# A change to a kernel

A Trainium2 kernel in Tile. Each change is traced through the code before it is run; then its result is given, and at the end why.

## The inputs

From the reference program:

~~~python
D_MODEL = 1024
BATCH = 1
SEQ = 512
DEPTH = 1
N_META = 16
BLOCK = 128
LEAD_PAD = BLOCK - N_META
SB_HEAD_DIM = 64
SB_WIDTH = D_MODEL // 2
SB_HEADS = SB_WIDTH // SB_HEAD_DIM
HG_HEAD_DIM = 128
HG_WIDTH = D_MODEL - SB_WIDTH
HG_HEADS = HG_WIDTH // HG_HEAD_DIM
MIX_WIDTH = SB_WIDTH + HG_WIDTH
IN_SPLITS = [SB_WIDTH, SB_WIDTH, SB_WIDTH, HG_WIDTH, HG_WIDTH, HG_WIDTH, HG_WIDTH]
IN_PROJ_WIDTH = sum(IN_SPLITS)
N_GROUPS = 4
EXPERTS_PER_GROUP = 8
N_EXPERTS = N_GROUPS * EXPERTS_PER_GROUP
TOP_K_IN_GROUP = 2
EXPERT_FF = D_MODEL // 2
MOE_BLOCK = 128
EPS = 1e-6
CHUNK = 64
CONV_CH = D_MODEL
CONV_K = 31
D_INNER = 2 * D_MODEL
HEAD_DIM = 64
N_HEADS = D_INNER // HEAD_DIM
N_GROUPS_2 = 8
HEADS_PER_GROUP = N_HEADS // N_GROUPS_2
D_STATE = 128
SSM_CONV_K = 4
XBC_CH = D_INNER + 2 * N_GROUPS_2 * D_STATE
FFN_HIDDEN = ((8 * D_MODEL // 3 + 255) // 256) * 256
RMS_EPS = 1e-6
LN_EPS = 1e-5
OFF_Z = 2 * CONV_CH
OFF_XBC = OFF_Z + D_INNER
OFF_DT = OFF_XBC + XBC_CH
def setup_inputs(seed=0):
    out = dict(first_inputs(seed))
    for name, value in second_inputs(seed + 1).items():
        if name != "x":
            out[name + "_2"] = value
    return out
def setup_inputs(seed=0):
    import zlib
    import numpy as np
    out = dict(_drawn_inputs(seed))
    spreads = {}
    factors = {'b_router_group': 2.891,
     'b_router_expert': 4.405,
     'gate_b_2': 8.0,
     'glu_b_2': 5.987,
     'conv_dw_b_2': 3.212,
     'conv_ln_b_2': 6.348,
     'conv_pw_b_2': 3.91,
     'ssm_conv_b_2': 2.851}
    for name, (base, spread) in spreads.items():
        noise = np.random.default_rng([zlib.crc32(name.encode()), seed]).standard_normal(out[name].shape)
        drawn = base * np.exp(spread * noise) if base else spread * noise
        out[name] = jnp.asarray(drawn.astype(out[name].dtype))
    for name, factor in factors.items():
        out[name] = (out[name] * factor).astype(out[name].dtype)
    return out
~~~

## The kernel

This version passes the check below. Parts that the changes do not touch are left out, as marked.

~~~python
from contextlib import ExitStack, contextmanager, nullcontext
import concourse.bass as bass
import concourse.tile as tile
from concourse import mybir
from concourse._compat import with_exitstack
F32 = mybir.dt.float32
F32R = mybir.dt.float32r
BF16 = mybir.dt.bfloat16
I32 = mybir.dt.int32
U8 = mybir.dt.uint8
AF = mybir.ActivationFunctionType
OP = mybir.AluOpType
AX = mybir.AxisListType
PSUM = bass.MemoryType.PSUM
# ... lines 15 to 93 left out
def gemm_feat(g, ws, xh, xl, evac):
    for c in range(2 * len(ws)):
        wh, wl = split(g, ws[c // 2][:, :, (c % 2) * P:(c % 2 + 1) * P], (KD, P))
        ps = g.psum.tile([P, 512], F32, name="psg", tag="t4", bufs=5)
# ... lines 98 to 100 left out
def to_feat(g, x, gain, xh, xl, xf=None):
    nc = g.nc
    for k in range(KD):
        ps = g.psum.tile([P, 512], F32, name="pst", tag="g")
# ... lines 105 to 133 left out
def gemm_krow(g, src, nk, rowlen, xget, out_feat, evac, banks, tail=0, first=0, more=None, steps=False, kx=3):
# ... lines 135 to 137 left out
    for tag in banks:
        if tag[0] == "2":
            t = g.psum.tile([P, 2, 512], F32, name="acc" + tag, tag=tag[1:], bufs=3)
            acc += [t[:, 0], t[:, 1]]
        else:
            acc.append(g.psum.tile([P, 512], F32, name="acc" + tag, tag=tag))
# ... lines 144 to 197 left out
def gemm_tok4(g, ws, xh, xl, evac):
    ps = [g.psum.tile([P, 512], F32, name="pst4", tag="t4", bufs=5) for _ in range(NT)]
# ... lines 200 to 208 left out
def phase1(g, I, dbg):
# ... lines 210 to 225 left out
    psg = ps_st.enter_context(tc.tile_pool(name="ps1g", bufs=2, space=PSUM, side="right"))
    pst_st = ExitStack()
    g.psum = Tags(g=[psg], ho=[psg], t4=[pst_st.enter_context(tc.tile_pool(name="ps1", bufs=1, space=PSUM))])
# ... lines 229 to 256 left out
    for n in range(2):
        ps = g.psum.tile([P, 4, P], F32, name="pgn", tag="g")
# ... lines 259 to 262 left out
    for c in range(NT):
# ... lines 264 to 266 left out
        for i in range(2):
            ps = g.psum.tile([P, 4, P], F32, name="pst", tag="t4", bufs=5)
# ... lines 269 to 279 left out
    ps = g.psum.tile([P, 512], F32, name="psv", tag="g")
# ... lines 281 to 289 left out
    ps = g.psum.tile([P, 512], F32, name="pst", tag="g")
# ... lines 291 to 355 left out
    def meta_tok(ws):
        ps = g.psum.tile([P, 512], F32, name="psm", tag="t4", bufs=5)
# ... lines 358 to 363 left out
        ps = g.psum.tile([P, 512], F32, name="psm", tag="t4", bufs=5)
# ... lines 365 to 398 left out
    def head_norm(ps, sq, ones, scale, gain, idx):
        nc.scalar.activation(sq, ps, AF.Square)
        pm = g.psum.tile([P, 512], F32, name="psn", tag="g")
# ... lines 402 to 405 left out
    def hg_heads(hh):
        H = []
        for h in hh:
            q = Ctx()
            q.hs, q.hq = slice(h * P, (h + 1) * P), mix[:, 4 + h]
            ps = g.psum.tile([P, 512], F32, name="psb", tag="g")
# ... lines 412 to 415 left out
            ps = g.psum.tile([P, 512], F32, name="psk", tag="g")
# ... lines 417 to 428 left out
        def level(q, b, lh, rh):
            pl = g.psum.tile([P, NT, P], F32, name="psl", tag="g")
# ... lines 431 to 445 left out
                nc.scalar.activation(dif, dif, AF.Abs)
                nc.scalar.activation(dif, dif, AF.Exp, scale=-1.0)
                nc.gpsimd.tensor_tensor(uv[:, :, :b], dv[:, :, :b], kv[:, :, :b], op=OP.mult)
                V.tensor_tensor(uv[:, :, b:], dv[:, :, b:], qv[:, :, b:], op=OP.mult)
                level(q, b, U, U)
        for q in H:
            dif = ht("dif", bufs=3)
            U = ht("U", bufs=3)
            dv = dif.rearrange("p (n b) -> p n b", b=8)
            bv = q.bc.rearrange("p (n b) -> p n b", b=8)
            V.tensor_tensor(dv, bv, bv[:, :, 3:4].to_broadcast([P, T // 8, 8]), op=OP.subtract)
            V.tensor_scalar(dif, dif, 80.0, -80.0, op0=OP.min, op1=OP.max)
            nc.scalar.activation(U, dif, AF.Exp, scale=-1.0)
            nc.scalar.activation(dif, dif, AF.Exp)
            nc.gpsimd.tensor_tensor(U, U, q.kt, op=OP.mult)
            V.tensor_tensor(dif, dif, q.hq, op=OP.mult)
            level(q, 0, U, dif)
        for h, q in zip(hh, H):
            ps = g.psum.tile([P, 3, P], F32, name="pss", tag="g")
            for c in range(3):
                nc.tensor.matmul(ps[:, c], trisl, logf[:, c, q.hs], start=True, stop=True)
            kd = ht("kd", (P, 3, P))
            nc.scalar.activation(kd, ps, AF.Exp)
            nc.gpsimd.tensor_tensor(kd, kd, kin[:, :3, q.hs], op=OP.mult)
            pv = g.psum.tile([P, NT, P], F32, name="pkv", tag="g")
            nc.tensor.matmul(pv[:, 3, :], kim[:, q.hs], ihm[:, q.hs], start=True, stop=True)
            for c in range(3):
                nc.tensor.matmul(pv[:, c, :], kd[:, c], ih[:, c, q.hs], start=True, stop=True)
            S = ht("S", (P, NT, P))
            V.tensor_copy(S[:, 0], pv[:, 3])
            for c in range(3):
                V.scalar_tensor_tensor(S[:, c + 1], S[:, c], q.eb[:, c:c + 1], pv[:, c], op0=OP.mult, op1=OP.add)
            o = g.psum.tile([P, 512], F32, name="oh", tag="ho", bufs=1)
            for c in range(NT):
                cs = slice(c * P, (c + 1) * P)
                nc.tensor.matmul(o[:, cs], ih[:, c, q.hs], q.sc[:, c], start=True, stop=False)
                nc.tensor.matmul(o[:, cs], S[:, c], q.qb[:, cs], start=False, stop=True)
            head_norm(o, ht("sq"), g.ones, 1.0 / P, vec[:, o_hg + h:o_hg + h + 1], 4 + h)
            nc.gpsimd.tensor_tensor(mix[:, 4 + h], mix[:, 4 + h], mix[:, h], op=OP.mult)
    def v_proj():
        w = w_rows(1024)
        gemm_tok4(g, w, xh, xl, lambda c, ps: V.tensor_copy(vt[:, c], ps))
        V.tensor_copy(vm, meta_tok(w))
    def k_proj():
        w = w_cols(512)
        gemm_feat(g, w, xh, xl, lambda c, ps: V.tensor_copy(kT[:, c], ps))
        ps = g.psum.tile([P, 4, 32], F32, name="psm", tag="t4", bufs=5)
        for c in range(4):
            for k in range(KD):
                nc.tensor.matmul(ps[:, c], w[c // 2][:, k, (c % 2) * P:(c % 2 + 1) * P], xmT[:, k],
                                 start=(k == 0), stop=(k == KD - 1))
        V.tensor_copy(kmT, ps)
    def q_proj():
        gemm_feat(g, w_cols(0), xh, xl, lambda c, ps: nc.scalar.activation(qT[:, c], ps, AF.Copy, scale=0.125))
    def softplus(z, out, tmp):
        nc.scalar.activation(tmp, z, AF.Abs)
        nc.scalar.activation(tmp, tmp, AF.Exp, scale=-1.0)
        nc.scalar.activation(tmp, tmp, AF.Ln, bias=1.0)
        V.scalar_tensor_tensor(out, z, 0.0, tmp, op0=OP.max, op1=OP.add)
    def sb_pair(hp):
        run = runs = None
        def parts(name, x, n):
            if n < 256:
                return (x,)
            pool = sp_ if name == "s" else sq_
            hi = pool.tile([P, 2, 512], F32R, name=name + "h", bufs=2)
            lo = pool.tile([P, 2, 512], F32R, name=name + "l", bufs=2)
            V.tensor_copy(hi[:, :, :n], x[:, :, :n])
            (V if name == "s" else nc.gpsimd).tensor_tensor(lo[:, :, :n], x[:, :, :n], hi[:, :, :n], op=OP.subtract)
            return hi, lo
        def minus(zz, name, xs, a, n, last):
            ms = {("tri", 1): ntri, ("tri", 2): ntr, ("ones", 1): nones, ("ones", 2): nor}
            for i, x in enumerate(xs):
                nc.tensor.matmul(zz, ms[name, len(xs)], x[:, a, :n], start=False,
                                 stop=(last and i == len(xs) - 1), skip_group_check=True)
        o = g.psum.tile([P, 512], F32, name="o", tag="o", bufs=1)
        for j in (3, 2, 1, 0):
            N = T - P * j
            z = g.psum.tile([P, 2, 512], F32, name="z", tag="z", bufs=3)
            for a in range(2):
                nc.tensor.matmul(z[:, a, :N], kT[64 * a:64 * a + 64, hp, P * j:P * j + P],
                                 qT[64 * a:64 * a + 64, hp, P * j:], start=True, stop=False,
                                 skip_group_check=True)
            if j == 3:
                nc.tensor.matmul(o, zb, zb[:, 0:1].to_broadcast([1, 512]), start=True, stop=False, skip_group_check=True)
            tmp = sp_.tile([P, 2, 512], F32, name="sbt", tag="sbt", bufs=2)
            spt = sp_.tile([P, 2, 512], F32, name="spt", tag="spt", bufs=4)
            softplus(z[:, :, :N], spt[:, :, :N], tmp[:, :, :N])
            dg = spt[:, :, :P]
            nc.gpsimd.affine_select(out=dg, in_=dg, pattern=[[0, 2], [1, P]], compare_op=OP.is_gt,
                                    fill=0.0, base=0, channel_multiplier=-1)
            sums = parts("s", spt, N)
            for a in range(2):
                minus(z[:, a, :N], "tri", sums, a, N, run is None)
                if run is not None:
                    minus(z[:, a, P:N], "ones", runs, a, N - P, True)
            wt = sq_.tile([P, 2, 512], F32, name="wt", tag="wt", bufs=2)
            nc.scalar.activation(wt[:, :, :N], z[:, :, :N], AF.Exp)
            dg = wt[:, :, :P]
            nc.gpsimd.affine_select(out=dg, in_=dg, pattern=[[0, 2], [1, P]], compare_op=OP.is_gt,
                                    fill=0.0, base=0, channel_multiplier=-1)
            if run is not None:
                nc.gpsimd.tensor_tensor(spt[:, :, P:N], spt[:, :, P:N], run[:, :, :N - P], op=OP.add)
            run, runs = spt, (sums if run is None else parts("r", spt, N))
            for a in range(2):
                h = 2 * hp + a
                nc.tensor.matmul(o[64 * a:64 * a + 64, P * j:], vt[:, j, 64 * h:64 * h + 64], wt[:, a, :N],
                                 start=False, stop=False, skip_group_check=True, tile_position=(0, 64 * a))
        zm = g.psum.tile([P, 512], F32, name="zm", tag="g")
        for a in range(2):
            nc.tensor.matmul(zm[32 * a:32 * a + 32, :], kmT[64 * a:64 * a + 64, hp, :],
                             qT[64 * a:64 * a + 64, hp, :], start=True, stop=False, skip_group_check=True,
                             tile_position=(64 * a, 32 * a))
        tmp, spm, wm = (sq_.tile([P, 512], F32, name=n) for n in ("mt", "spm", "wm"))
        softplus(zm[:64], spm[:64], tmp[:64])
        nc.tensor.matmul(zm[:64], ntri32[:64, :64], spm[:64], start=False, stop=False, skip_group_check=True)
        for a in range(2):
            for i, r in enumerate(runs):
                nc.tensor.matmul(zm[:64], nom[:, 32 - 32 * a:96 - 32 * a], r[:, a, :], start=False,
                                 stop=(a + i == 2), skip_group_check=True)
        nc.scalar.activation(wm[:64], zm[:64], AF.Exp)
        for a in range(2):
            h = 2 * hp + a
            nc.tensor.matmul(o[64 * a:64 * a + 64, :], vm[32 * a:32 * a + 32, 64 * h:64 * h + 64],
                             wm[32 * a:32 * a + 32, :], start=False, stop=True, skip_group_check=True,
                             tile_position=(32 * a, 64 * a))
        head_norm(o, sq_.tile([P, 512], F32, name="sq", bufs=2) if hp < 3 else kT[:, 3], b64, 1.0 / 64,
                  vec[:, o_sb + hp:o_sb + hp + 1], hp)
    pre = nc.scalar.preload_act_table_set("natural_log_exp_and_others")
    tc.keep_in_program_order(pre)
    with tc.issue_after(pre.ins):
        w = w_rows(2560)
        gemm_tok4(g, w, xh, xl, lambda c, ps: V.tensor_copy(ih[:, c], ps))
        V.tensor_copy(ihm, meta_tok(w)[:NMETA])
        nc.scalar.activation(logf, logf, AF.Ln)
        nc.scalar.activation(lfm, lfm, AF.Ln)
        ps = g.psum.tile([P, 512], F32, name="pss", tag="g")
        nc.tensor.matmul(ps[:NMETA], trisl[:NMETA, :NMETA], lfm, start=True, stop=True)
        nc.scalar.activation(lfm, ps[:NMETA], AF.Exp)
        nc.gpsimd.tensor_tensor(kim, kim, lfm, op=OP.mult)
        hg_heads((0, 1))
        k_proj()
        hg_heads((2, 3))
        q_proj()
        v_proj()
        xt_st.close()
        pst_st.close()
        a_st, b_st = ExitStack(), ExitStack()
        sp_ = b_st.enter_context(tc.tile_pool(name="sb", bufs=1, side="right"))
        ntr, nor = (sp_.tile([P, P], F32R, name=n) for n in ("ntr", "nor"))
        V.tensor_copy(ntr, ntri)
        V.tensor_copy(nor, nones)
        nom = sp_.tile([P, 96], F32R, name="nom")
        V.tensor_scalar(nom, nones[:, :96], 0.0, None, op0=OP.mult)
        V.tensor_copy(nom[:, 32:64], nones[:, :32])
        sq_ = b_st.enter_context(tc.tile_pool(name="sb2", bufs=1, side="right"))
        psz = a_st.enter_context(tc.tile_pool(name="ps1z", bufs=1, space=PSUM))
        ps_st.close()
        hg_st.close()
        pso = a_st.enter_context(tc.tile_pool(name="ps1o", bufs=1, space=PSUM, side="right"))
        g.psum = Tags(z=[psz, psz, pso], g=[psz], o=[pso])
        route_consts(g, I)
        p3_loads(g, I, kp)
        p3_params(g, g.psum)
        for hp in range(4):
            sb_pair(hp)
        b_st.close()
        k_st.close()
    if dbg is not None and "o_sbT" in dbg:
        for i in range(4):
            nc.sync.dma_start(dbg["o_sbT"][i * P:(i + 1) * P, :], mix[:, i])
            nc.sync.dma_start(dbg["o_hgT"][i * P:(i + 1) * P, :], mix[:, 4 + i])
    h = x
    g.rb = ExitStack()
    ringb = g.rb.enter_context(tc.tile_pool(name="ringb", bufs=NB))
    g.rp = g.rb.enter_context(tc.tile_pool(name="route", bufs=1))
    rt = route_tiles(g)
    mn_st = g.mn_st = ExitStack()
    mnp = mn_st.enter_context(tc.tile_pool(name="mnp", bufs=1))
    mnl = g.mnl = mnp.tile([P, NT, D], F32R, name="mnl")
    g.mnh = None
    w_st = ExitStack()
    g.split = w_st.enter_context(tc.tile_pool(name="split1", bufs=4, side="right"))
    g.kx = w_st.enter_context(tc.tile_pool(name="kx0", bufs=1, side="right"))
    got = {}
    def loads():
        for c in range(NT):
            nc.scalar.dma_start(x[:, c], dap(x_ap, c * P * D, [[D, P], [1, D]]))
        g.wr = g.kx.tile([P, KD, 36], F32, name="wr")
        nc.scalar.dma_start(g.wr[:, :, 0:4], dap(I["w_router_group"], 0, [[4, P], [4 * P, KD], [1, 4]]))
        nc.scalar.dma_start(g.wr[:, :, 4:36], dap(I["w_router_expert"], 0, [[32, P], [32 * P, KD], [1, 32]]))
        V.tensor_tensor(g.wr, g.wr, g.gcol[:, :, None].to_broadcast([P, KD, 36]), op=OP.mult)
    def evac(i, ps):
        got["ps", i] = ps
        if i == 0:
            loads()
        if i >= 6:
            yield from chunk(i // 2, (i % 2,), (ps,))
        elif i % 2:
            yield from chunk(i // 2, (0, 1), (got["ps", i - 1], ps))
    def chunk(c, ns, banks):
        if 0 in ns:
            got["ss"] = g.kx.tile([P, 4], F32, name="ss", tag="ss", bufs=4)
            got["pl"] = banks[0]
        ss, bank = got["ss"], got["pl"]
        pl = bank[:, :36]
        hT = {}
        for n, ps in zip(ns, banks):
            hv = h[:, c, 512 * n:512 * n + 512]
            V.tensor_add(hv, hv, ps)
        yield
        for n, ps in zip(ns, banks):
            for k in range(4):
                kk = 4 * n + k
                nc.tensor.transpose(ps[:, k * P:(k + 1) * P], h[:, c, kk * P:(kk + 1) * P], g.ident)
        for n, ps in zip(ns, banks):
            hT[n] = g.kx.tile([P, 4, P], F32, name="hT", bufs=3)
            V.tensor_copy(hT[n], ps.rearrange("p (k t) -> p k t", k=4))
            junk = g.kx.tile([P, 512], BF16, name="junk")
            nc.scalar.activation(junk, h[:, c, 512 * n:512 * n + 512], AF.Square, accum_out=ss[:, n:n + 1])
        if 1 in ns:
            rs = g.rsn[:, c:c + 1]
            V.tensor_add(ss[:, 2:3], ss[:, 0:1], ss[:, 1:2])
            nc.scalar.activation(ss[:, 3:4], ss[:, 2:3], AF.Ln, bias=g.eps, scale=1.0 / D)
            nc.scalar.activation(rs, ss[:, 3:4], AF.Exp, scale=-0.5)
        yield
        for n in ns:
            for k in range(4):
                nc.tensor.matmul(pl, hT[n][:, k], g.wr[:, 4 * n + k], start=(n + k == 0), stop=(n == 1 and k == 3))
        if 1 not in ns:
            return
        if 1 in ns:
            V.scalar_tensor_tensor(g.L[:, c], pl, rs, g.br, op0=OP.mult, op1=OP.add)
            if g.mnh is None:
                g.mnh = mixp.tile([P, NT, D], F32R, name="mnh", tag="mix")
            mnh = g.mnh
            nc.scalar.activation(mnh[:, c], h[:, c], AF.Copy, scale=rs)
            for n in range(2):
                v = slice(512 * n, 512 * n + 512)
                t = g.kx.tile([P, 512], F32, name="mnt")
                nc.scalar.activation(t, h[:, c, v], AF.Copy, scale=rs)
                nc.gpsimd.tensor_tensor(mnl[:, c, v], t, mnh[:, c, v], op=OP.subtract)
        choose(g, rt, c)
        if c == 0:
            yield
            yield
            yield
            places(g, rt, 0, bank)
        got[c] = bank
        if c < NT - 1:
            return
        got["pz"] = [g.psum.tile([P, 2, 2, 2 * P], F32, name="pz", tag="z", bufs=3) for _ in range(2)]
# ... lines 698 to 812 left out
def moe(g, I, h, dbg):
# ... lines 814 to 870 left out
    pp = ps2.enter_context(tc.tile_pool(name="ps2", bufs=1, space=PSUM))
# ... lines 872 to 934 left out
    def sums(c, n, ps, ohT, yh, yl):
# ... lines 936 to 939 left out
        nc.gpsimd.tensor_tensor(hp[:, c, ns], tt[:, c, ns], gpr[:, ns], op=OP.mult)
# ... lines 941 to 988 left out
    for p in range(NE // 2):
# ... lines 990 to 992 left out
        if p % 2 == 0:
            og2 = onehots(p // 2)
            xg = gather() if p else xg0
            if p == NE // 2 - 2:
                mn_st.close()
                hp = tt_st.enter_context(tc.tile_pool(name="hpp", bufs=1, side="right")).tile(
                    [P, NT, D], F32, name="hp")
# ... lines 1000 to 1043 left out
            ps = pp.tile([P, 512], F32, name="py", tag="y", bufs=2)
# ... lines 1045 to 1067 left out
    for c in range(NT):
# ... lines 1069 to 1078 left out
        for i in range(2):
            ps = pp.tile([P, 4, P], F32, name="pst", tag=("g", "y")[i], bufs=2)
            for k in range(4):
                nc.tensor.matmul(ps[:, k], hp[:, c, (4 * i + k) * P:(4 * i + k + 1) * P], dg, start=True, stop=True)
# ... lines 1083 to 1125 left out
def p3_params(g, pp):
    nc, V, cp, q = g.nc, g.nc.vector, g.const, g.p3
    def turn(name):
        ps = pp.tile([P, 512], F32, name="psv", tag="g")
        nc.tensor.transpose(ps[:, :P], q.raw[name], g.ident)
        o = cp.tile([P, P], F32, name=name)
        V.tensor_copy(o, ps[:, :P])
        return o
    q.tb, q.tg, q.tsc, q.tdw = turn("tb"), turn("tg"), turn("tsc"), [turn("tdw0"), turn("tdw1")]
    for t in q.tdw:
        V.tensor_scalar(t, t, 0.5, None, op0=OP.mult)
    q.half = cp.tile([P, P], F32, name="half")
    V.tensor_scalar(q.half, q.tb, 0.5, None, op0=OP.mult)
    q.halfg = cp.tile([P, P], F32, name="halfg")
    V.tensor_scalar(q.halfg, q.tg, 0.5, None, op0=OP.mult)
    V.tensor_scalar(q.dsk, q.dsk, 0.5, None, op0=OP.mult)
def phase3(g, I, h, out, dbg):
# ... lines 1143 to 1152 left out
    g.psum = pp = ps_st.enter_context(tc.tile_pool(name="ps3", bufs=2, space=PSUM))
# ... lines 1154 to 1583 left out
~~~

## The check

Each version is built for the chip and then run in the instruction-level simulator with its race detector on. The run must end, and the outputs must be finite and agree with the reference within bounds. A version can fail by a data race, a semaphore race, a deadlock, NaN or inf, wrong values, a read of memory that it has not written, or a refusal by the build. The simulator fills memory that was never written with NaN and refuses most reads of bytes that still belong to an earlier tile. Tile gives a tile its slot at its first write; tiles of one tag take their slots in the order in which the code first writes them, while other ready work may be reordered; a deadlock over slots is found when the kernel is built.

## Change 1, to the kernel above

~~~diff
--- before.py
+++ after.py
@@ -526,7 +526,7 @@
                 nc.tensor.matmul(z[:, a, :N], kT[64 * a:64 * a + 64, hp, P * j:P * j + P],
                                  qT[64 * a:64 * a + 64, hp, P * j:], start=True, stop=False,
                                  skip_group_check=True)
-            if j == 3:
+            if j == 2:
                 nc.tensor.matmul(o, zb, zb[:, 0:1].to_broadcast([1, 512]), start=True, stop=False, skip_group_check=True)
             tmp = sp_.tile([P, 2, 512], F32, name="sbt", tag="sbt", bufs=2)
             spt = sp_.tile([P, 2, 512], F32, name="spt", tag="spt", bufs=4)
~~~

### Trace

1. The diff has one hunk, in `sb_pair`: the guard `if j == 3:` becomes `if j == 2:`. It moves the matmul `nc.tensor.matmul(o, zb, zb[:, 0:1].to_broadcast([1, 512]), start=True, stop=False, ...)` from the first trip of `for j in (3, 2, 1, 0)` to the second. It touches the PSUM tile `o` (tag `o`, `bufs=1`, one bank, all 512 columns) and reads `zb`. No shape, tag, semaphore or operand changes.

2. Operand legality: `o` is [P, 512] F32, exactly 2 KiB per partition, and the operands are the ones used before, so the instruction form is the same. `zb` is defined in lines left out, but its definition precedes both trips. Space is untouched.

3. First trip, j = 3, N = 512 - 384 = 128. The z matmuls run with `start=True` into `z[:, a, :128]`. The zeroing matmul is now skipped. `softplus`, `parts` (which returns `(x,)` because 128 < 256), `minus` and the Exp into `wt` follow. Then `nc.tensor.matmul(o[64 * a:64 * a + 64, P * j:], vt[:, j, ...], wt[:, a, :N], start=False, ...)` writes columns 384:512 of partitions 0:64 and 64:128. This is now the first write of `o`, hence the point where `o` takes its slot.

4. Can that write sum onto something foreign? The Trainium skill on PSUM says that a matmul without first_mm adds where the bit is set and overwrites where it is clear, and that the bits belong to physical PSUM. For hp = 0 the `pso` bank comes from space used by the earlier pools; its exact bits depend on placement. For hp = 1 the single `o` slot held the previous `o`, whose 512 columns were all written by matmuls, so the bits are set there and the j = 3 product adds to the previous pair's output. Stale bytes are thus taken into an accumulation. Whether the simulator counts that accumulation as a refused read is not shown by the printed lines.

5. Second trip, j = 2, N = 256. After the two z matmuls, the moved matmul runs with `start=True` on the whole of `o`. Is it ordered after the j = 3 value matmuls? Both write columns 384:512 of the same tile, so the dependency is write after write; both are on TensorE, where the skill states that matmuls start and complete in program order. The sequence is therefore fixed: value of j = 3, then zero.

6. What does the zeroing do? It clears the bits of the bank on all four quadrants and overwrites 128 partitions by 512 columns with the product of zeros. The stale sum of step 4 vanishes, which rules out it reaching the output as NaN. The j = 3 product in columns 384:512 vanishes with it.

7. Is the j = 3 block added again? The j = 2 value matmul adds `vt[:, 2]` to columns 256:512, j = 1 adds `vt[:, 1]` to 128:512, j = 0 adds `vt[:, 0]` to 0:512. The meta part adds `vm` to all columns. None of them reads `vt[:, 3]`, so the lost block never returns.

8. Size of the loss: queries 384 to 511 lose every weighted value of keys 384 to 511 under the strict causal mask (`compare_op=OP.is_gt`). Query 511 loses its 127 nearest keys. `run` and `runs` still carry block 3's softplus sums, so the remaining weights stay discounted for a block whose values are gone. This holds for all four hp, thus all eight SB heads, in a quarter of the tokens. `head_norm(o, ...)` rescales the wrong vector but cannot recover its direction; the result enters `mix` and then the routing.

9. Could the moved first write form a slot cycle? The `o` slot of pair hp + 1 waits for the readers in `head_norm` of pair hp. Those need `zm`, `pm` and earlier value matmuls of pair hp, none of which needs the next `o`. No cycle follows. A second engine on the `o` bank appears only in `head_norm`, after the final writes, ordered by a read after write.

10. Forecast: the loss of block 3 in columns 384:512 is certain on every schedule and finite, so wrong values are the likely result. The rival is a refusal at the j = 3 accumulation onto an earlier tile's bytes, which would be met sooner if the simulator treats accumulation as such a read.

Verdict before the run: it gives wrong values (chance of passing: 2 in 100).

### Result

The version read memory that it had not written, or went out of bounds.

~~~text
RuntimeError: Attempt to read data for psum tensor o_1919 (id: 98) accessed memory that's potentially conflicting with
  - psn_1552 (line 39, id: 82)
~~~

## Trying a fix

Step 4 found it: `o_1919` (id 98) accumulates at j = 3 over bytes of `psn_1552` (id 82, line 39), the `head_norm` tile. A repair must put the j = 3 value products after the `start=True` zeroing, which step 6 shows would erase them, while leaving that zeroing at j = 2.

~~~diff
--- before.py
+++ after.py
@@ -529,4 +529,8 @@
             if j == 2:
                 nc.tensor.matmul(o, zb, zb[:, 0:1].to_broadcast([1, 512]), start=True, stop=False, skip_group_check=True)
+                for a in range(2):
+                    h = 2 * hp + a
+                    nc.tensor.matmul(o[64 * a:64 * a + 64, P * 3:], vt[:, 3, 64 * h:64 * h + 64], wt[:, a, :P],
+                                     start=False, stop=False, skip_group_check=True, tile_position=(0, 64 * a))
             tmp = sp_.tile([P, 2, 512], F32, name="sbt", tag="sbt", bufs=2)
             spt = sp_.tile([P, 2, 512], F32, name="spt", tag="spt", bufs=4)
@@ -548,5 +552,5 @@
                 nc.gpsimd.tensor_tensor(spt[:, :, P:N], spt[:, :, P:N], run[:, :, :N - P], op=OP.add)
             run, runs = spt, (sums if run is None else parts("r", spt, N))
-            for a in range(2):
+            for a in range(2 if j < 3 else 0):
                 h = 2 * hp + a
                 nc.tensor.matmul(o[64 * a:64 * a + 64, P * j:], vt[:, j, 64 * h:64 * h + 64], wt[:, a, :N],
~~~

The zeroing becomes the first write of `o`, and the two deferred products then add block 3 once to columns 384:512. `wt` still names the j = 3 tile there, because the j = 2 tile is made later; its two slots suffice, and no new tile is made. The longer life of that `wt` and the later slot of `o` need nothing that waits on them, so a slot cycle is unlikely. A pass is expected. Chance of passing: 95 in 100.

The patched version passed the check.

The run confirms that the check passes with `o` zeroed at j = 2 and the j = 3 products behind it; a chip was not tried. The patch cures the fault and gives up issuing block 3's products in their own trip. "A repair must put" is too strong: `start=True` on those two products and `start=False` on the zeroing should also serve, by the PSUM rule (not run). The hunks were tested only together.

## Why change 1 failed

The PSUM page of the Trainium skill gives the rule: without first_mm a matmul adds where the written bit is set, and an add reads the old bytes. Before the change the zeroing at j = 3 cleared the bank's bits and wrote all 512 columns ahead of every adding matmul.

On a chip the same zeroing at j = 2 would overwrite the stale sum, so that read alone does no lasting harm. It would also erase the j = 3 product, which no later matmul restores, so the outputs would be wrong (by the code; not run).

The trace in hindsight. Step 4 reached the cause, then left it open: "Whether the simulator counts that accumulation as a refused read is not shown by the printed lines." The stated check refuses most reads of bytes that still belong to an earlier tile, and the rule cited in that same step makes an add onto a set bit such a read. `ps_st.close()` followed by `pso` on the same side showed that earlier tiles' bytes were likely there for pair 0 as well.

Step 10 then ranked by certainty over all schedules, though the j = 3 matmul precedes the j = 2 one on the same engine in every schedule, so the read is met first. Step 6 looked only at whether the stale sum reaches an output, which does not matter to a check at the access.

Step 8 is slightly off: under the strict mask query 384 has no key in block 3, so queries 385 to 511 lose values. The lost block of steps 6 to 8 is a real second fault by the code, which the run ended too early to show; the patched version lacks it, since its zeroing precedes every value matmul.

To carry over. When the `start=True` matmul that opens a PSUM accumulation moves or goes, find the matmul that now writes the tile first: if it has `start=False`, it may read whatever an earlier tile left in that bank, and a later `start=True` overwrites the sums under its own output. Elsewhere in the bank, in the quadrants it writes, it leaves the data but clears the bits, so the next add there overwrites.
